# A change to a kernel

A Trainium2 kernel in raw Bass. Each change is traced through the code before it is run; then its result is given, and at the end why.

## The inputs

From the reference program:

~~~python
D_MODEL = 1024
BATCH = 1
SEQ = 512
DEPTH = 2
MEM_LEN = 256
N_EVEN = (DEPTH + 1) // 2
N_ODD = DEPTH // 2
MIX_WIDTH = D_MODEL
EPS = 1e-6
Q_BLOCK = 128
HGRN_DIM = 128
HGRN_WIDTH = MIX_WIDTH // 2
HGRN_HEADS = HGRN_WIDTH // HGRN_DIM
HGRN_CHUNK = 64
DIFF_WIDTH = MIX_WIDTH - HGRN_WIDTH
DIFF_HEADS = 4
DIFF_V_DIM = DIFF_WIDTH // DIFF_HEADS
DIFF_QK_DIM = DIFF_V_DIM // 2
FOX_WIDTH = MIX_WIDTH // 2
FOX_HEADS = 8
FOX_DIM = FOX_WIDTH // FOX_HEADS
CONV_CH = MIX_WIDTH - FOX_WIDTH
CONV_WIDTH = 31
XATTN_HEADS = 4
XATTN_DIM = D_MODEL // XATTN_HEADS
D_FF = 2816
EVEN_IN = 4 * HGRN_WIDTH + 3 * DIFF_WIDTH
EVEN_SPLITS = [HGRN_WIDTH, 2 * HGRN_WIDTH, 3 * HGRN_WIDTH, 4 * HGRN_WIDTH,
               4 * HGRN_WIDTH + DIFF_WIDTH, 4 * HGRN_WIDTH + 2 * DIFF_WIDTH]
ODD_IN = 3 * FOX_WIDTH + FOX_HEADS + 2 * CONV_CH
ODD_SPLITS = [FOX_WIDTH, 2 * FOX_WIDTH, 3 * FOX_WIDTH, 3 * FOX_WIDTH + FOX_HEADS,
              3 * FOX_WIDTH + FOX_HEADS + CONV_CH]
~~~

The reference program's inputs, by name, type and shape:

~~~text
x: float32 [1, 512, 1024]
mem: float32 [1, 256, 1024]
ffn_norm_pre: float32 [2, 2, 1024]
ffn_norm_post: float32 [2, 2, 1024]
ffn_w_gate: float32 [2, 2, 1024, 2816]
ffn_w_up: float32 [2, 2, 1024, 2816]
ffn_w_down: float32 [2, 2, 2816, 1024]
mix_norm_pre: float32 [2, 1024]
mix_norm_post: float32 [2, 1024]
even_w_in: float32 [1, 1024, 3584]
even_w_out: float32 [1, 1024, 1024]
hgrn_lb_logits: float32 [1, 512]
hgrn_norm_g: float32 [1, 512]
diff_lambda: float32 [1, 4, 64]
diff_norm_g: float32 [1, 512]
odd_w_in: float32 [1, 1024, 2568]
odd_w_out: float32 [1, 1024, 1024]
fox_f_bias: float32 [1, 8]
conv_w: float32 [1, 31, 512]
conv_b: float32 [1, 512]
conv_ln_g: float32 [1, 512]
conv_ln_b: float32 [1, 512]
xattn_norm_pre: float32 [2, 1024]
xattn_norm_post: float32 [2, 1024]
mem_norm_g: float32 [2, 1024]
xattn_w_q: float32 [2, 1024, 1024]
xattn_w_kv: float32 [2, 1024, 2048]
xattn_w_o: float32 [2, 1024, 1024]
~~~

## The kernel

This version passes the check below. Parts that the changes do not touch are left out, as marked.

~~~python
import math
from collections import Counter
import numpy as np
import concourse.bass as bass
from concourse import mybir
D = 1024
SEQ = 512
MEM = 256
FF = 2816
DEPTH = 2
assert (DEPTH + 1) // 2 == 1
P = 128
KT = D // P
TT = SEQ // P
MT = MEM // P
EPS = 1e-6
KV_GROUPS = 2 * D // 256
GC = 512
PK = 2
RAW_SLOTS = 4
# ... lines 21 to 26 stand in the diff
FF_PASSES = ((0, 6), (6, 5))
NEG = -1e30
FFN_PRE, FFN_POST, MIX_PRE, MIX_POST, X_PRE, X_POST = 0, 32, 64, 80, 96, 112
MEM_G, HGRN_G, DIFF_G, CONV_B, LN_G, LN_B, CONV_TAPS = 128, 144, 148, 152, 156, 160, 164
N_VEC = CONV_TAPS + CONV_W * CONV_T
# ... lines 32 to 34 left out
        for n, (g0, ng) in enumerate(FF_PASSES):
# ... lines 36 to 46 left out
EVEN_COLS = [("a_f", 512), ("a_q", 0), ("a_g", 1536), ("a_i", 1024), ("b_q", 2048), ("b_k", 2560), ("b_v", 3072)]
ODD_COLS = [("d_a", 1544), ("d_g", 2056), ("c_f", 1536), ("c_q", 0), ("c_k", 512), ("c_v", 1024)]
# ... lines 49 to 51 left out
def build(nc, A, out):
    f32, f32r, bf16, i8 = mybir.dt.float32, mybir.dt.float32r, mybir.dt.bfloat16, mybir.dt.int8
    ALU, ACT, AX = mybir.AluOpType, mybir.ActivationFunctionType, mybir.AxisListType
    MUL, ADD, SUB = ALU.mult, ALU.add, ALU.subtract
# ... lines 56 to 58 left out
    def place(name, shape, dt=f32, at=None, size=FLOAT):
# ... lines 60 to 64 left out
        return nc.alloc_sbuf_tensor_at(name, shape, dt, offset=at)
# ... lines 66 to 70 left out
    xhi = place("xhi", [P, KT, SEQ], f32r)
    xlo = place("xlo", [P, KT, SEQ], f32r)
    raw = place("raw", [P, RAW_SLOTS, PK, GC])
    whi = place("whi", [P, SPLIT_SLOTS, PK, GC], f32r)
    wlo = place("wlo", [P, SPLIT_SLOTS, PK, GC], f32r)
    memT = place("memT", [P, KT, MEM])
    ring_at = top[0]
    ring = place("ring", [P, 4, SEQ])
    rsb = place("rsb", [P, SEQ])
    ident = place("ident", [P, P])
    ones = place("ones", [P, P])
    vec = place("vec", [P, N_VEC])
    neg_half = place("neg_half", [P, 16])
    var = place("var", [P, 16])
    rstd = place("rstd", [P, 16])
# ... lines 86 to 100 left out
    rows = place("rows", [P, 3, P], f32, at(3072))
# ... lines 102 to 107 left out
    square_sum = place("square_sum", [P, SEQ], f32, at(11520))
    out_rows = place("out_rows", [P, TT, D], f32, at(0))
    mid_hi = place("mid_hi", [P, 12, SEQ], f32r, at(0))
    mid_lo = place("mid_lo", [P, 12, SEQ], f32r, at(6144))
# ... lines 112 to 149 left out
    PS = nc.alloc_psum_tensor("ps", [P, 8, 512], f32)
    flat = lambda t: t.rearrange("p a b -> p (a b)")
    blocks_of = lambda b0, b1: PS[:, b0:b1, :].rearrange("p a (b j) -> p (a b) j", j=P)
    def sem(name):
        return nc.alloc_semaphore(name)
    x_loaded, mem_loaded, rows_loaded, small_loaded, stored = map(sem, (
        "x_loaded", "mem_loaded", "rows_loaded", "small_loaded", "stored"))
    raw_full = [sem(f"raw_full{i}") for i in range(RAW_SLOTS)]
    hi_made, lo_made, pieces_used = map(sem, ("hi_made", "lo_made", "pieces_used"))
# ... lines 159 to 162 left out
    transposed = sem("transposed")
    h_ready, xhi_ready, xlo_ready, m_hi_ready, m_lo_ready = map(sem, (
        "h_ready", "xhi_ready", "xlo_ready", "m_hi_ready", "m_lo_ready"))
    h_squared, h_added, h_summed, ring_squared, ring_summed = map(sem, (
        "h_squared", "h_added", "h_summed", "ring_squared", "ring_summed"))
    var_ready, rstd_ready, mean_ready, spread_ready, spread_used = map(sem, (
# ... lines 169 to 175 stand in the diff
        "probsT_ready", "probsT_copied", "o_ready", "o_copied"))
    head_scaled, kv_copied = sem("head_scaled"), sem("kv_copied")
    softplus_ready, level_diff, level_exp, level_ready, level_scores, level_merged = map(sem, (
        "softplus_ready", "level_diff", "level_exp", "level_ready", "level_scores", "level_merged"))
    decay_ready, cross_ready, cross_scores, cross_copied, cum_ready, cum_hi_ready, cum_lo_ready = map(sem, (
        "decay_ready", "cross_ready", "cross_scores", "cross_copied", "cum_ready", "cum_hi_ready", "cum_lo_ready"))
# ... lines 182 to 195 stand in the diff
        return min(2 + n, 12)
    def straight(kind, ng):
# ... lines 198 to 205 left out
        return kind in ("even_in", "odd_in", "xq") or (kind == "gate_up" and arg[1] == 0)
    def gain_of(kind, l, arg):
        return {"even_in": MIX_PRE, "odd_in": MIX_PRE, "xq": X_PRE}[kind] + l * KT if kind != "gate_up" else \
            FFN_PRE + (2 * l + arg[0]) * KT
    def ends_sublayer(kind, arg):
        return kind in ("mix_out", "xo") or (kind == "down" and arg[1] == 1)
# ... lines 212 to 217 stand in the diff
            self.made, self.seen, self.last = Counter(), Counter(), None
            self.piece = self.group = 0
        def run(self, ins, s=None, n=1):
            s = self.chain if s is None else s
            self.made[s.name] += n
            ins.then_inc(s, n)
            self.last = (s, self.made[s.name])
        def own(self):
            self.eng.wait_ge(*self.last)
        def await_(self, s, n=1):
            self.seen[s.name] += n
            self.eng.wait_ge(s, self.seen[s.name])
        def release_banks(self):
# ... lines 231 to 236 stand in the diff
    def _(sp):
        sp.dma_start(x_in[:], A["x"][0].rearrange("(t p) d -> p t d", p=P)).then_inc(x_loaded, 16)
# ... lines 239 to 287 left out
        piece = 0
        for kind, l, arg, ng, np_ in STAGES:
# ... lines 290 to 303 left out
            for g in range(ng):
                for kp in range(group_pieces(kind, g, np_)):
# ... lines 306 to 312 left out
                    elif kind == "odd_in":
                        name, c0 = ODD_COLS[g]
                        w = A["odd_w_in"][l // 2]
                        src = forget_rows(w, c0) if name == "c_f" else two_rows(w, 2 * kp, c0)
                    else:
                        w = {"mix_out": A["even_w_out" if l % 2 == 0 else "odd_w_out"][l // 2],
                             "xq": A["xattn_w_q"][l], "xo": A["xattn_w_o"][l]}[kind]
                        src = two_rows(w, 2 * kp, g * GC)
# ... lines 321 to 335 stand in the diff
        g = nc.gpsimd
# ... lines 337 to 341 left out
        E.run(g.memset(ones[:], 1.0))
        E.run(g.memset(neg_half[:], -0.5))
# ... lines 344 to 352 stand in the diff
            E.run(g.iota(position[:], pattern=[[1, SEQ]], base=0, channel_multiplier=0,
# ... lines 354 to 377 left out
        def split(base):
            slot = base % RAW_SLOTS
            pool.wait_ge(hi_made, base + 1)
            pool.wait_ge(lo_made, base + RAW_SLOTS)
            g.tensor_tensor(flat(wlo[:, slot]), flat(raw[:, slot]), flat(whi[:, slot]).bitcast(f32),
                            SUB).then_inc(lo_made, 1)
        power(MT)
        def add_input_squares():
            E.await_(h_squared)
            for k in range(1, KT):
                E.await_(h_squared)
                if k > 1:
                    E.own()
                E.run(g.tensor_tensor(y[:, 0, :], y[:, 0, :], y[:, k, :], ADD), h_added)
        def add_result_squares():
            n = E.made[ring_summed.name]
            E.await_(ring_squared)
            for k in range(1, ADDED):
                E.await_(ring_squared)
# ... lines 397 to 404 left out
        for kind, l, arg, ng, np_ in STAGES:
# ... lines 406 to 430 left out
            elif kind == "odd_in":
# ... lines 432 to 440 left out
                power(TT)
                E.made[ring_summed.name] += CONV_T
# ... lines 443 to 449 stand in the diff
        a = nc.scalar.activation
        def split(base, g=0):
            slot = base % RAW_SLOTS
            act.wait_ge(raw_full[slot], 32 * (base // RAW_SLOTS + 1) + 32 * g)
            act.wait_ge(pieces_used, base + 1 + 4 * g)
            a(flat(whi[:, slot]), flat(raw[:, slot]), ACT.Copy).then_inc(hi_made, 1)
        def split_next():
# ... lines 457 to 475 stand in the diff
            E.run(a(xhi[:, k, :], y[:, k, :], ACT.Copy), xhi_ready)
        def memory_input(l):
            for k in range(KT):
                E.run(a(m_hi[l % 2][:, k, :], memT[:, k, :], ACT.Copy,
                        scale=vec[:, MEM_G + l * KT + k:MEM_G + l * KT + k + 1]), m_hi_ready)
# ... lines 481 to 524 left out
# ... lines 525 to 538 stand in the diff
                        if not (skip_split and kp == 0):
                            split(base + kp + LOOKAHEAD, g)
                    act.wait_ge(gate_scaled, n)
                    a(gate[:], gate[:], ACT.Silu).then_inc(gate_silu, 1)
                    act.wait_ge(product_ready, n)
                    a(mid_hi[:, tile, :], up[:], ACT.Copy).then_inc(mid_hi_ready, 1)
# ... lines 545 to 554 left out
                E.piece += 4 * ng
# ... lines 556 to 567 stand in the diff
                        for c in range(4):
                            E.await_(y_ready)
# ... lines 570 to 666 left out
            if kind == "xq":
# ... lines 668 to 671 left out
# ... lines 672 to 683 stand in the diff
        v = nc.vector
        def split(base, g=0):
            slot = base % RAW_SLOTS
            dve.wait_ge(hi_made, base + 1 + 4 * g)
            v.tensor_tensor(flat(wlo[:, slot]), flat(raw[:, slot]), flat(whi[:, slot]).bitcast(f32),
                            SUB).then_inc(lo_made, 1)
        def split_next():
            if E.piece + LOOKAHEAD < total_pieces:
                split(E.piece + LOOKAHEAD)
            E.piece += 1
        def variance(src, n, cols):
            E.run(v.tensor_scalar(var[:, 0:cols], src, 1.0 / n, EPS, MUL, ADD), var_ready)
        def input_stats(bank, by_token=False):
# ... lines 697 to 699 left out
            if by_token:
                dve.wait_ge(rstd_ready, E.seen[rstd_ready.name])
                E.run(v.tensor_copy(rstd_in[:], rstd[:, 0:TT]))
        def input_spread(bank):
# ... lines 704 to 741 stand in the diff
# ... lines 742 to 765 left out
            if with_kv:
                E.piece += KV_PIECES
                dve.wait_ge(lo_made, E.piece + LOOKAHEAD + RAW_SLOTS)
# ... lines 769 to 771 left out
# ... lines 772 to 778 stand in the diff
        E.run(v.tensor_scalar(vec[:, FFN_POST:FFN_POST + 32], vec[:, FFN_POST:FFN_POST + 32], 0.5, None, MUL))
# ... lines 780 to 807 left out
        def convolve(n):
            for _ in range(n):
# ... lines 810 to 817 stand in the diff
            stats = from_h(kind, arg)
            other = 4 * ((E.group + 1) % 2)
# ... lines 820 to 827 stand in the diff
                    dve.wait_ge(pieces_used, base + 4 + SPLIT_SLOTS + 4 * g)
# ... lines 829 to 852 left out
                E.group += ng
# ... lines 854 to 860 stand in the diff
# ... lines 861 to 864 left out
# ... lines 865 to 888 stand in the diff
                            E.run(v.tensor_copy(y[:, k, :], PS[:, bank + c, :]), y_ready)
# ... lines 890 to 934 left out
            if kind == "even_in":
# ... lines 936 to 955 left out
                def level_sub(n):
                    L = LEVELS[n]
# ... lines 958 to 1069 left out
            if kind == "xq":
                attention(8, lambda i: MEM, False, x_probs[l % 2],
# ... lines 1072 to 1085 stand in the diff
        mm = nc.tensor.matmul
        def three(out_ap, lh, ll, rh, rl, start, stop, skip_group_check=False):
            mm(out_ap, lh, rl, start=start, stop=False, skip_group_check=skip_group_check)
            mm(out_ap, ll, rh, start=False, stop=False, skip_group_check=skip_group_check)
            return mm(out_ap, lh, rh, start=False, stop=stop, skip_group_check=skip_group_check)
# ... lines 1091 to 1112 left out
        def spread(bank, c0=0, fresh=True, src=rstd, ready=rstd_ready):
            if fresh:
                E.await_(ready)
            for t in range(TT):
                last = mm(PS[:, bank, t * P:(t + 1) * P], src[:, c0 + t:c0 + t + 1].broadcast_to([P, P]), ident[:],
                          start=True, stop=True)
            E.run(last, spread_ready)
        def column_sums(bank, c0, tile, start, stop):
            for t in range(TT):
                last = mm(PS[:, bank, c0 + t:c0 + t + 1], tile[:, t * P:(t + 1) * P], ones[:, 0:1],
                          start=start and t == 0, stop=stop and t == TT - 1, skip_group_check=True)
            return last
# ... lines 1125 to 1137 stand in the diff
            def scores(i):
# ... lines 1139 to 1176 left out
        def weights(base, g=0):
            pe.wait_ge(lo_made, base + 1 + RAW_SLOTS + 4 * g)
        def feature_major(slot, kp, n_kp, bank, src_hi, src_lo, k_of, n=SEQ):
            for i in range(PK):
                k = k_of(kp, i)
                for c in range(4):
                    cols = slice(c * P, (c + 1) * P)
# ... lines 1184 to 1199 stand in the diff
                for t in range(tiles):
                    toks = slice(t * P, (t + 1) * P)
# ... lines 1202 to 1205 left out
        def forget_gates(slot, bank):
            w = [t[:, slot].rearrange("p a (b n) -> p (a b) n", n=P) for t in (whi, wlo)]
            for k in range(KT):
                last = three(PS[:, bank, :], w[0][:, k, :], w[1][:, k, :], xhi[:, k, :], xlo[:, k, :],
                             k == 0, k == KT - 1)
            return last
        T = nc.tensor.transpose
# ... lines 1213 to 1219 left out
        pe.wait_ge(h_ready, 1)
        n1 = CONV_TAPS - MEM_G
        n2 = CONV_W * CONV_T
# ... lines 1223 to 1229 stand in the diff
            for t in range(MT):
                last = T(memo[:, k, t * P:(t + 1) * P], mem_in[:, t, k * P:(k + 1) * P], ident[:])
# ... lines 1232 to 1247 stand in the diff
                        if kp == 0:
                            pe.wait_ge(bank_free[group % 2], group // 2 + n)
# ... lines 1250 to 1273 stand in the diff
            for g in range(straight(kind, ng)):
# ... lines 1275 to 1277 left out
                bank = 4 * (E.group % 2)
# ... lines 1279 to 1299 stand in the diff
                    E.piece += 1
                    if kind == "mix_out" and l % 2 == 1 and g == 0 and kp == 0:
                        spread(other + 1, src=var, ready=mean_ready)
                    if kind == "mix_out" and l % 2 == 1 and g == 0 and kp == 1:
                        for c in range(CONV_T):
                            E.await_(ring_squared)
# ... lines 1306 to 1308 left out
                    if kind == "mix_out" and l % 2 == 0 and g == 0 and kp == 0:
# ... lines 1310 to 1334 stand in the diff
                level_bank = 4 - b_bank
# ... lines 1336 to 1449 left out
            if kind == "xq":
# ... lines 1451 to 1460 left out
                def pv(i, o):
                    pair = i // TT
                    for m in range(2):
                        for half in range(2):
                            n = 2 * m + half
                            c = (4 * pair + n) * P
                            for kt in range(MT):
                                last = mm(o[:, n * P:(n + 1) * P], x_v[l % 2][:, kt, c:c + P], x_probs[l % 2][1][:, 2 * m + kt, :],
# ... lines 1469 to 1486 stand in the diff
          "diff_norm_g", "odd_w_in", "odd_w_out", "fox_f_bias", "conv_w", "conv_b", "conv_ln_g", "conv_ln_b",
# ... lines 1488 to 1501 left out
~~~

## The check

Each version is built for the chip and then run in the instruction-level simulator with its race detector on. The run must end, and the outputs must be finite and agree with the reference within bounds. A version can fail by a data race, a semaphore race, a deadlock, NaN or inf, wrong values, a read of memory that it has not written, or a refusal by the build. The simulator fills memory that was never written with NaN and refuses most reads of bytes that still belong to an earlier tile.

## Change 1, to the kernel above

~~~diff
--- before.py
+++ after.py
@@ -21,6 +21,7 @@
 SPLIT_SLOTS = 4
 LOOKAHEAD = 3
 HEAD = 128
+HALF = SEQ // 2
 FOX_HEADS = 8
 CONV_W = 31
 CONV_T = 4
@@ -169,7 +170,8 @@
         "var_ready", "rstd_ready", "mean_ready", "spread_ready", "spread_used"))
     gate_scaled, up_scaled, gate_silu, product_ready, mid_hi_ready, mid_lo_ready = map(sem, (
         "gate_scaled", "up_scaled", "gate_silu", "product_ready", "mid_hi_ready", "mid_lo_ready"))
-    y_tile_done, y_ready, proj_ready, v_ready, y_mixed = map(sem, ("y_tile_done", "y_ready", "proj_ready", "v_ready", "y_mixed"))
+    half_bank_done, y_ready, y_copied, proj_ready, v_ready, y_mixed = map(sem, (
+        "half_bank_done", "y_ready", "y_copied", "proj_ready", "v_ready", "y_mixed"))
     scores_ready, negmax_ready, exp_done, probs_ready = map(sem, (
         "scores_ready", "negmax_ready", "exp_done", "probs_ready"))
     probsT_ready, probsT_copied, o_ready, o_copied = map(sem, (
@@ -182,14 +184,15 @@
     sigmoid_ready, conv_ready, conv_added, conv_summed, conv_centred, conv_scaled = map(sem, (
         "sigmoid_ready", "conv_ready", "conv_added", "conv_summed", "conv_centred", "conv_scaled"))
     y_silu = sem("y_silu")
-    out_copied, odd_out_copied = sem("out_copied"), sem("odd_out_copied")
+    out_copied, last_out_copied = sem("out_copied"), sem("last_out_copied")
     STAGES = stages()
     total_pieces = sum(ng * n for _, _, _, ng, n in STAGES) - 3 * (DEPTH // 2)
     SQUARES_AT = [5, 9, 13]
     SPREAD_AT = [1, 2, 3, 4, 6, 10, 14]
     SCALED_AT = [n + 2 for n in SPREAD_AT]
     HI_AT = [n + 1 for n in SCALED_AT[:4]]
-    ADDED = 6
+    ADDED = 4
+    TOKENS = [slice(0, HALF), slice(HALF, SEQ)]
     KV_PIECES = 2 * KV_GROUPS
     A_GROUPS = 4
     def b_pieces(n):
@@ -212,6 +215,11 @@
     def post_gain(kind, l, arg):
         return {"mix_out": MIX_POST, "xo": X_POST}[kind] + l * KT if kind != "down" else \
             FFN_POST + (2 * l + arg[0]) * KT
+    def next_gain(n_stage):
+        return gain_of(*STAGES[n_stage + 1][:3]) if n_stage + 1 < len(STAGES) else None
+    def out_bank(t, group):
+        free, last = 4 * (group % 2), 4 * ((group + 1) % 2)
+        return (free, free + 2, last, free)[t]
     class Engine:
         def __init__(self, eng, chain):
             self.eng, self.chain = eng, chain
@@ -231,6 +239,8 @@
             self.eng.wait_ge(*self.last).then_inc(bank_free[self.group % 2], 1)
         def group_done(self):
             self.eng.wait_ge(pieces_used, self.piece + SPLIT_SLOTS)
+    def half_bank(bank, half, b):
+        return PS[:, bank + 2 * half + b, :].rearrange("p (a n) -> p a n", n=HALF)
     block_ctx = nc.Block()
     block = block_ctx.__enter__()
     @block.sync
@@ -321,15 +331,10 @@
                     load(piece, 0, src)
                     piece += 1
         assert piece == total_pieces
-        for i in range(2):
-            for t in range(TT):
-                if i and t % 2:
-                    sp.wait_ge(odd_out_copied, t // 2 + 1)
-                else:
-                    sp.wait_ge(out_copied, t + 1 if i == 0 else TT + t // 2 + 1)
-                sp.dma_start(out[0, t * P:(t + 1) * P, i * SEQ:(i + 1) * SEQ],
-                             out_rows[:, t, i * SEQ:(i + 1) * SEQ]).then_inc(stored, 16)
-        sp.wait_ge(stored, 16 * 2 * TT)
+        for t in range(TT):
+            sp.wait_ge(*((out_copied, t + 1) if t < TT - 1 else (last_out_copied, 1)))
+            sp.dma_start(out[0, t * P:(t + 1) * P, :], out_rows[:, t, :]).then_inc(stored, 16)
+        sp.wait_ge(stored, 16 * TT)
     @block.gpsimd
     def _(pool):
         E = Engine(pool, pool_step)
@@ -344,9 +349,9 @@
         on_diagonal(ident[:], [[-1, P]])
         E.own()
         pool.wait_ge(*E.last).then_inc(consts_ready, 1)
-        def power(n):
+        def power(n, c0=0):
             E.await_(var_ready)
-            E.run(g.tensor_tensor(rstd[:, 0:n], var[:, 0:n], neg_half[:, 0:n], ALU.pow), rstd_ready)
+            E.run(g.tensor_tensor(rstd[:, c0:c0 + n], var[:, c0:c0 + n], neg_half[:, 0:n], ALU.pow), rstd_ready)
         def make_tables():
             on_diagonal(head_sel_f[:], [[-1, FOX_HEADS], [0, P]])
             on_diagonal(ident_bf[:], [[-1, P]])
@@ -443,7 +448,8 @@
                 E.seen[ring_squared.name] += CONV_T
             elif ends_sublayer(kind, arg):
                 add_result_squares()
-                power(TT)
+                for half in range(2):
+                    power(2, 2 * half)
     @block.scalar
     def _(act):
         E = Engine(act, scalar_step)
@@ -457,19 +463,61 @@
             if E.piece + LOOKAHEAD < total_pieces:
                 split(E.piece + LOOKAHEAD)
             E.piece += 1
-        def open_input(gain):
-            for k0 in range(0, KT, 2):
-                for k in (k0, k0 + 1):
-                    E.await_(h_ready)
-                    E.run(a(xhi[:, k, :], h[:, k, :], ACT.Copy, scale=vec[:, gain + k:gain + k + 1]), xhi_ready)
-                for k in (k0, k0 + 1):
-                    E.run(a(y[:, k, :], h[:, k, :], ACT.Square), h_squared)
-            split(E.piece + LOOKAHEAD)
+        def open_pair(half, j, gain):
+            for k in (2 * j, 2 * j + 1):
+                E.await_(h_ready)
+                E.run(a(xhi[:, k, TOKENS[half]], h[:, k, TOKENS[half]], ACT.Copy,
+                        scale=vec[:, gain + k:gain + k + 1]), xhi_ready)
+        def square_pair(half, j):
+            E.run(a(y[:, 2 * j:2 * j + 2, TOKENS[half]], h[:, 2 * j:2 * j + 2, TOKENS[half]], ACT.Square), h_squared)
+        def open_second(gain):
+            for j in range(KT // 2):
+                square_pair(0, j)
+            for j in range(KT // 2):
+                open_pair(1, j, gain)
+                square_pair(1, j)
+        def close_squares(kind, bank, half):
+            for b in range(2):
+                rows = y[:, 4 + 2 * b:6 + 2 * b, TOKENS[half]]
+                if kind == "down":
+                    E.await_(y_ready)
+                    square_into_ring(rows)
+                else:
+                    if half and b:
+                        E.group_done()
+                    else:
+                        E.await_(half_bank_done)
+                    square_into_ring(half_bank(bank, half, b))
+                    E.run(a(rows, half_bank(bank, half, b), ACT.Copy), y_copied)
+        def close_sublayer(kind, bank, n, gain):
+            for _ in range(n - 3):
+                split_next()
+            close_squares(kind, bank, 0)
+            split_next()
+            split_next()
+            if gain is not None:
+                open_pair(0, 0, gain)
+            split_next()
+            if gain is not None:
+                open_pair(0, 1, gain)
+            close_squares(kind, bank, 1)
+            if kind != "down":
+                E.release_banks()
+            else:
+                E.seen[half_bank_done.name] += 3
+            if gain is not None:
+                open_pair(0, 2, gain)
+                open_pair(0, 3, gain)
+                split(E.piece + LOOKAHEAD)
+                open_second(gain)
         def square_into_ring(src):
             n = E.made[ring_squared.name]
             if n >= 4:
                 act.wait_ge(ring_summed, n - 3)
-            E.run(a(ring[:, n % 4, :], src, ACT.Square), ring_squared)
+            dst = ring[:, n % 4, :]
+            if len(src.shape) == 3:
+                dst = dst.rearrange("p (a n) -> p a n", n=HALF)
+            E.run(a(dst, src, ACT.Square), ring_squared)
         def input_hi(k, ready=None):
             if ready is not None:
                 E.await_(ready)
@@ -525,14 +573,17 @@
         for p in range(LOOKAHEAD):
             split(p)
         E.await_(vec_ready)
+        act.wait_ge(h_ready, 2 * KT)
+        for j in range(KT // 2):
+            open_pair(0, j, FFN_PRE)
+        split(LOOKAHEAD)
+        open_second(FFN_PRE)
         mids = 0
-        for kind, l, arg, ng, np_ in STAGES:
+        for n_stage, (kind, l, arg, ng, np_) in enumerate(STAGES):
             base_piece = E.piece
             early = from_h(kind, arg)
             if kind == "kv":
                 continue
-            if early:
-                open_input(gain_of(kind, l, arg))
             if kind == "gate_up":
                 def body(base, g, n, tile, skip_split=False):
                     for kp in range(4):
@@ -556,12 +607,16 @@
                 E.group += ng
                 continue
             for g in range(straight(kind, ng)):
+                bank = 4 * (E.group % 2)
+                if ends_sublayer(kind, arg) and g == 1:
+                    close_sublayer(kind, bank, np_, next_gain(n_stage))
+                    E.group += 1
+                    continue
                 for kp in range(group_pieces(kind, g, np_)):
                     if early and g == 0 and kp == 0:
                         E.piece += 1
                     else:
                         split_next()
-                bank = 4 * (E.group % 2)
                 name = column_name(kind, g)
                 if kind in ("mix_out", "xo", "down"):
                     if ends_sublayer(kind, arg):
@@ -672,12 +727,9 @@
                 E.own()
                 for k in range(4, KT):
                     input_hi(k)
-        act.wait_ge(transposed, KT + 2 + 1)
-        for t in range(TT):
-            E.run(a(out_rows[:, t, 0:SEQ], PS[:, 2 * t, :], ACT.Copy), out_copied)
-        for t in range(0, TT, 2):
-            act.wait_ge(transposed, KT + 2 + 1 + t + 1)
-            E.run(a(out_rows[:, t, SEQ:], PS[:, 2 * t + 1, :], ACT.Copy), out_copied)
+        for t in range(TT - 1):
+            act.wait_ge(transposed, KT + 2 + t + 1)
+            E.run(a(out_rows[:, t, :], flat(PS[:, out_bank(t, E.group):out_bank(t, E.group) + 2, :]), ACT.Copy), out_copied)
     @block.vector
     def _(dve):
         E = Engine(dve, vector_step)
@@ -704,38 +756,96 @@
             E.await_(spread_ready)
             E.run(v.tensor_copy(rsb[:], PS[:, bank + 1, :]), spread_used)
             E.own()
-        def input_lo(k, gain=None):
+        def input_lo(k):
             E.await_(xhi_ready)
-            if gain is None:
-                E.run(v.tensor_tensor(xlo[:, k, :], y[:, k, :], xhi[:, k, :].bitcast(f32), SUB), xlo_ready)
-            else:
-                E.run(v.scalar_tensor_tensor(out=xlo[:, k, :], in0=h[:, k, :], scalar=vec[:, gain + k:gain + k + 1],
-                                             in1=xhi[:, k, :].bitcast(f32), op0=MUL, op1=SUB), xlo_ready)
+            E.run(v.tensor_tensor(xlo[:, k, :], y[:, k, :], xhi[:, k, :].bitcast(f32), SUB), xlo_ready)
+        def open_lo(half, j, gain):
+            toks = TOKENS[half]
+            for k in (2 * j, 2 * j + 1):
+                E.await_(xhi_ready)
+                E.run(v.scalar_tensor_tensor(out=xlo[:, k, toks], in0=h[:, k, toks],
+                                             scalar=vec[:, gain + k:gain + k + 1],
+                                             in1=xhi[:, k, toks].bitcast(f32), op0=MUL, op1=SUB), xlo_ready)
         def memory_lo(l):
             for k in range(KT):
                 E.await_(m_hi_ready)
                 c = MEM_G + l * KT + k
                 E.run(v.scalar_tensor_tensor(out=m_lo[:, k, :], in0=memT[:, k, :], scalar=vec[:, c:c + 1],
                                              in1=m_hi[l % 2][:, k, :].bitcast(f32), op0=MUL, op1=SUB), m_lo_ready)
-        def close_sublayer(kind, l, arg, bank, next_gain):
-            E.await_(ring_summed, 8)
-            variance(PS[:, bank, 0:TT], D, TT)
-            E.seen[rstd_ready.name] += 1
-            E.await_(spread_ready)
+        def close_sublayer(kind, l, arg, bank, n, next_gain):
             gain = post_gain(kind, l, arg)
-            for k0 in range(0, KT, 2):
-                scaled = []
-                for k in (k0, k0 + 1):
-                    E.run(v.tensor_tensor(y[:, k, :], y[:, k, :], PS[:, (bank + 5) % 8, :], MUL),
-                          spread_used if k == KT - 1 else None)
-                    scaled.append(E.last)
-                for k, done in zip((k0, k0 + 1), scaled):
-                    dve.wait_ge(*done)
-                    E.run(v.scalar_tensor_tensor(out=h[:, k, :], in0=y[:, k, :], scalar=vec[:, gain + k:gain + k + 1],
-                                                 in1=h[:, k, :], op0=MUL, op1=ADD), h_ready)
-                if next_gain is not None:
-                    input_lo(k0, next_gain)
-                    input_lo(k0 + 1, next_gain)
+            opens = next_gain is not None
+            def evict(half):
+                if kind != "down":
+                    return
+                for b in range(2):
+                    if half and b:
+                        E.group_done()
+                    else:
+                        E.await_(half_bank_done)
+                    rows = y[:, 4 + 2 * b:6 + 2 * b, TOKENS[half]]
+                    E.run(v.tensor_tensor(rows, half_bank(bank, half, b), rows, ADD), y_ready)
+            def half_variance(half):
+                E.await_(ring_summed, 6 if half == 0 else 2)
+                E.run(v.tensor_scalar(var[:, 2 * half:2 * half + 2], PS[:, bank + 2 * half, 0:2], 1.0 / D, EPS,
+                                      MUL, ADD), var_ready)
+                E.seen[rstd_ready.name] += 1
+            scaled = {}
+            def scale(half, j):
+                if j == 0:
+                    E.await_(spread_ready)
+                rows = y[:, 2 * j:2 * j + 2, TOKENS[half]]
+                by = PS[:, bank + 2 * half + 1, 0:HALF].unsqueeze(1).broadcast_to([P, 2, HALF])
+                E.run(v.tensor_tensor(rows, rows, by, MUL), spread_used if j == KT // 2 - 1 else None)
+                scaled[half, j] = E.last
+            def add(half, j):
+                dve.wait_ge(*scaled[half, j])
+                for k in (2 * j, 2 * j + 1):
+                    hk = h[:, k, TOKENS[half]]
+                    E.run(v.scalar_tensor_tensor(out=hk, in0=y[:, k, TOKENS[half]],
+                                                 scalar=vec[:, gain + k:gain + k + 1], in1=hk, op0=MUL, op1=ADD), h_ready)
+            def lo(half, j):
+                if opens:
+                    open_lo(half, j, next_gain)
+            for _ in range(n - 3):
+                split_next()
+            evict(0)
+            half_variance(0)
+            split_next()
+            scale(0, 0)
+            scale(0, 1)
+            add(0, 0)
+            split_next()
+            add(0, 1)
+            lo(0, 0)
+            split_next()
+            lo(0, 1)
+            evict(1)
+            if kind == "down":
+                E.release_banks()
+            else:
+                E.seen[half_bank_done.name] += 3
+            scale(0, 2)
+            scale(0, 3)
+            add(0, 2)
+            add(0, 3)
+            half_variance(1)
+            lo(0, 2)
+            lo(0, 3)
+            if opens:
+                split(E.piece + LOOKAHEAD)
+            scale(1, 0)
+            scale(1, 1)
+            add(1, 0)
+            add(1, 1)
+            lo(1, 0)
+            scale(1, 2)
+            add(1, 2)
+            lo(1, 1)
+            scale(1, 3)
+            add(1, 3)
+            lo(1, 2)
+            lo(1, 3)
         def attention(n_steps, nk_of, differential, buffers=fox_probs, meanwhile=None, with_kv=False):
             probs, _ = buffers
             for i in range(n_steps + 1):
@@ -772,7 +882,7 @@
         E.run(v.tensor_reduce(out=lam[:, 0:2], in_=lam_in[:, 0:4:2, :], axis=AX.X, op=ADD), lam_exp)
         for k in range(KT):
             E.await_(transposed)
-            E.run(v.tensor_copy(h[:, k, :], PS[:, k, :]), h_ready)
+            E.run(v.tensor_copy(h[:, k, :], PS[:, k, :]), h_ready, 2)
         E.await_(transposed)
         E.run(v.tensor_copy(vec[:], PS[:, 0, 0:N_VEC]))
         E.own()
@@ -810,8 +920,11 @@
                 next(conv_left, None)
         for p in range(LOOKAHEAD):
             split(p)
-        for k in range(KT):
-            input_lo(k, FFN_PRE)
+        for half in range(2):
+            for j in range(KT // 2):
+                open_lo(half, j, FFN_PRE)
+            if half == 0:
+                split(LOOKAHEAD)
         mids = 0
         for n_stage, (kind, l, arg, ng, np_) in enumerate(STAGES):
             base_piece = E.piece
@@ -820,8 +933,9 @@
             if kind == "gate_up":
                 def body(base, g, n, tile, with_stats=False, bank=0):
                     for kp in range(4):
-                        split(base + kp + LOOKAHEAD, g)
-                        if kp == 0 and with_stats:
+                        if not (with_stats and kp == 0):
+                            split(base + kp + LOOKAHEAD, g)
+                        if kp == 2 and with_stats:
                             input_stats(other)
                     if with_stats:
                         input_spread(other)
@@ -854,7 +968,6 @@
                 continue
             if kind == "kv":
                 continue
-            first_bank = 4 * (E.group % 2)
             if kind == "odd_in":
                 E.run(v.memset(u[:, :, 0:U0], 0.0))
             if kind == "even_in":
@@ -865,24 +978,25 @@
             for g in range(straight(kind, ng)):
                 bank = 4 * (E.group % 2)
                 name = column_name(kind, g)
+                if ends_sublayer(kind, arg) and g == 1:
+                    close_sublayer(kind, l, arg, bank, np_, next_gain(n_stage))
+                    E.group += 1
+                    continue
                 for kp in range(group_pieces(kind, g, np_)):
-                    split_next()
                     if stats and g == 0 and kp == 0:
+                        E.piece += 1
+                    else:
+                        split_next()
+                    if stats and g == 0 and kp == 2:
                         input_stats(other, kind != "xq")
                     if kind == "odd_in" and g >= 3:
                         convolve(5 if g < 5 else 2)
                 if stats and g == 0:
                     input_spread(other)
                 if kind in ("down", "mix_out", "xo"):
-                    by_tile = ends_sublayer(kind, arg) and g == 1
-                    if not by_tile:
-                        E.group_done()
+                    E.group_done()
                     for c in range(4):
                         k = 4 * g + c
-                        if by_tile and c < 3:
-                            E.await_(y_tile_done)
-                        elif by_tile:
-                            E.group_done()
                         if kind == "down" and arg[1] == 1:
                             E.run(v.tensor_tensor(y[:, k, :], PS[:, bank + c, :], y[:, k, :], ADD), y_ready)
                         else:
@@ -1072,14 +1186,9 @@
                           lambda i: input_lo(i - TT - 3) if i >= TT + 3 else None)
                 for k in range(2, KT):
                     input_lo(k)
-            if ends_sublayer(kind, arg):
-                nxt = next(((k2, l2, a2) for k2, l2, a2, _, _ in STAGES[n_stage + 1:]), None)
-                close_sublayer(kind, l, arg, first_bank, gain_of(*nxt) if nxt else None)
-        E.seen[transposed.name] += 1
-        for t in range(TT):
-            E.await_(transposed)
-            if t % 2:
-                E.run(v.tensor_copy(out_rows[:, t, SEQ:], PS[:, 2 * t + 1, :]), odd_out_copied)
+        E.await_(transposed, TT)
+        E.run(v.tensor_copy(out_rows[:, TT - 1, :], flat(PS[:, out_bank(3, E.group):out_bank(3, E.group) + 2, :])),
+              last_out_copied)
     @block.tensor
     def _(pe):
         E = Engine(pe, None)
@@ -1125,13 +1234,99 @@
         def square_sums(bank, c0):
             E.await_(ring_squared)
             E.run(column_sums(bank, c0, ring[:, E.made[ring_summed.name] % 4, :], True, True), ring_summed)
-        unread = [False, False]
-        def wait_banks(group):
+        unread = [0, 0]
+        def wait_read(group):
+            if unread[group % 2]:
+                E.await_(spread_used, unread[group % 2])
+                unread[group % 2] = 0
+        def wait_evicted(group):
             if group >= 2:
                 pe.wait_ge(bank_free[group % 2], group // 2)
-            if unread[group % 2]:
-                E.await_(spread_used)
-                unread[group % 2] = False
+        def wait_banks(group):
+            wait_evicted(group)
+            wait_read(group)
+        def half_piece(slot, kp, out_of, src_hi, src_lo, half, starts, stop, by_bank=False):
+            toks = TOKENS[half]
+            for c, i in [(c, i) for c in range(4) for i in range(PK)] if by_bank else \
+                    [(c, i) for i in range(PK) for c in range(4)]:
+                k = 2 * kp + i
+                cols = slice(c * P, (c + 1) * P)
+                last = three(out_of(c, half), whi[:, slot, i, cols], wlo[:, slot, i, cols],
+                             src_hi[:, k, toks], src_lo[:, k, toks], starts(c, half) and k == 0, stop and i == PK - 1,
+                             skip_group_check=True)
+                if by_bank and i == PK - 1 and c % 2 and (c, half) != (3, 1):
+                    E.run(last, half_bank_done)
+            return last
+        def result_sums(kind, bank, half):
+            if half == 0:
+                E.made[ring_summed.name] += ADDED
+                pe.wait_ge(ring_summed, E.made[ring_summed.name])
+                E.seen[ring_squared.name] += ADDED
+            E.await_(ring_squared, 2)
+            if kind != "down":
+                E.await_(y_copied, 2)
+            n = E.made[ring_summed.name]
+            tiles = [square_sum[:, TOKENS[half]]] + [ring[:, (n + b) % 4, TOKENS[i]] for b in range(2) for i in range(2)]
+            for j, tile in enumerate(tiles):
+                for t in range(2):
+                    last = mm(PS[:, bank + 2 * half, t:t + 1], tile[:, t * P:(t + 1) * P], ones[:, 0:1],
+                              start=j == 0 and t == 0, stop=j == len(tiles) - 1 and t == 1, skip_group_check=True)
+            E.run(last, ring_summed, 2)
+        def result_spread(bank, half):
+            E.await_(rstd_ready)
+            for t in range(2):
+                last = mm(PS[:, bank + 2 * half + 1, t * P:(t + 1) * P],
+                          rstd[:, 2 * half + t:2 * half + t + 1].broadcast_to([P, P]), ident[:], start=True, stop=True)
+            E.run(last, spread_ready)
+            unread[bank // 4] += 1
+        def last_group(kind, bank, n_kp, src_hi, src_lo, ready):
+            packed = lambda c, half: half_bank(bank, half, c // 2)[:, c % 2, :]
+            starts = lambda c, half: c % 2 == 0
+            base, lead = E.piece, n_kp - SPLIT_SLOTS
+            def piece(kp, half):
+                return half_piece((base + kp) % SPLIT_SLOTS, kp, packed, src_hi, src_lo, half, starts, kp == n_kp - 1,
+                                  kp == n_kp - 1)
+            for kp in range(n_kp):
+                weights(base + kp)
+                ready(kp)
+                piece(kp, 0)
+                if kp < lead:
+                    piece(kp, 1).then_inc(pieces_used, 1)
+            for kp in range(lead, n_kp):
+                piece(kp, 1).then_inc(pieces_used, 1)
+                if kp == lead:
+                    result_sums(kind, bank, 0)
+                if kp == lead + 1:
+                    result_spread(bank, 0)
+            E.piece += n_kp
+            E.group += 1
+        def first_group(ended):
+            base, bank, other = E.piece, 4 * (E.group % 2), 4 * ((E.group + 1) % 2)
+            ready = E.seen[xlo_ready.name] - 2 * KT
+            columns = lambda c, half: PS[:, bank + c, TOKENS[half]]
+            starts = lambda c, half: half == 0
+            for half in range(2):
+                for kp in range(4):
+                    if half == 0:
+                        weights(base + kp)
+                    pe.wait_ge(xlo_ready, ready + KT * half + 2 * kp + 2)
+                    last = half_piece((base + kp) % SPLIT_SLOTS, kp, columns, xhi, xlo, half, starts, kp == 3)
+                    if half:
+                        last.then_inc(pieces_used, 1)
+                    if half == 0 and kp == 0 and ended is not None:
+                        result_sums(ended, other, 1)
+                    if half == 0 and kp == 1 and ended is not None:
+                        result_spread(other, 1)
+                    if half and kp == 2:
+                        wait_evicted(E.group + 1)
+                        E.await_(h_added, KT - 1)
+                        E.run(column_sums(other, 0, y[:, 0, :], True, True), h_summed)
+                    if half and kp == 3:
+                        wait_read(E.group + 1)
+                        spread(other + 1)
+                        unread[(E.group + 1) % 2] = 1
+            E.piece += 4
+            E.group += 1
         def attention(n_steps, qk, blocks, pv, buffers=fox_probs, meanwhile=None, kv_layer=None, first=None):
             probs, _ = buffers
             e0 = E.seen[exp_done.name]
@@ -1184,16 +1379,6 @@
                     last = three(PS[:, bank + c, 0:n], whi[:, slot, i, cols], wlo[:, slot, i, cols],
                                  src_hi[:, k, :], src_lo[:, k, :], kp + i == 0, kp == n_kp - 1 and i == PK - 1)
             return last
-        def last_piece(slot, kp, bank, src_hi, src_lo, k_of):
-            for c in range(4):
-                cols = slice(c * P, (c + 1) * P)
-                for i in range(PK):
-                    k = k_of(kp, i)
-                    last = three(PS[:, bank + c, :], whi[:, slot, i, cols], wlo[:, slot, i, cols],
-                                 src_hi[:, k, :], src_lo[:, k, :], False, i == PK - 1)
-                if c < 3:
-                    E.run(last, y_tile_done)
-            return last
         def token_major(slot, kp, n_kp, bank, src_hi, src_lo, tiles):
             for i in range(PK):
                 k = 2 * kp + i
@@ -1223,7 +1408,7 @@
         T(PS[:, 0, 0:P], rows[:, 0, :], ident[:])
         T(PS[:, 0, P:P + n1], rows[0:n1, 1, :], ident[0:n1, 0:n1])
         E.run(T(PS[:, 0, CONV_TAPS:CONV_TAPS + n2], rows[0:n2, 2, :], ident[0:n2, 0:n2]), transposed)
-        pe.wait_ge(h_ready, KT)
+        pe.wait_ge(h_ready, 2 * KT)
         E.await_(mem_scaled, MT)
         memo = PS[:, 4:8, :].rearrange("p a (b j) -> p (a b) j", j=MEM)
         for k in range(KT):
@@ -1232,16 +1417,18 @@
         E.run(last, transposed)
         E.await_(memT_ready)
         E.seen[rstd_ready.name] += 1
-        mids = 0
+        mids, ended = 0, None
         for kind, l, arg, ng, np_ in STAGES:
             stats = from_h(kind, arg)
             if kind == "kv":
                 continue
-            if stats or kind in ("mix_out", "xo"):
+            if stats:
+                E.seen[xlo_ready.name] += 2 * KT
+            elif kind in ("mix_out", "xo"):
                 E.seen[xlo_ready.name] += KT
             x_ready = E.seen[xlo_ready.name] - KT
             if kind == "gate_up":
-                def body(base, g, group, n, with_stats=False):
+                def body(base, g, group, n):
                     bank = 4 * (group % 2)
                     for kp in range(4):
                         weights(base + kp, g)
@@ -1250,24 +1437,20 @@
                         pe.wait_ge(xlo_ready, x_ready + 2 * kp + 2)
                         slot = (base + kp) % SPLIT_SLOTS
                         feature_major(slot, kp, 4, bank, xhi, xlo, lambda a_, b_: 2 * a_ + b_).then_inc(pieces_used, 1)
-                        if with_stats and kp == 2:
-                            input_sums(group)
-                        if with_stats and kp == 3:
-                            spread(4 * ((group + 1) % 2) + 1)
-                            unread[(group + 1) % 2] = True
-                def input_sums(group):
-                    wait_banks(group + 1)
-                    E.await_(h_added, KT - 1)
-                    E.run(column_sums(4 * ((group + 1) % 2), 0, y[:, 0, :], True, True), h_summed)
                 first = straight_groups(ng)
                 for q in range(first):
-                    wait_banks(E.group + q)
-                    body(E.piece + 4 * q, 0, E.group + q, 0, stats and q == 0)
+                    wait_banks(E.group)
+                    if stats and q == 0:
+                        first_group(ended)
+                    else:
+                        body(E.piece, 0, E.group, 0)
+                        E.piece += 4
+                        E.group += 1
                 with pe.Fori(0, (ng - first) // 2) as i:
                     for q in range(2):
-                        body(E.piece + 4 * (first + q), 2 * i, E.group + first + q, i)
-                E.piece += 4 * ng
-                E.group += ng
+                        body(E.piece + 4 * q, 2 * i, E.group + q, i)
+                E.piece += 4 * (ng - first)
+                E.group += ng - first
                 continue
             if kind == "down":
                 m0, mids = mids, mids + np_
@@ -1279,21 +1462,28 @@
                 other = 4 * ((E.group + 1) % 2)
                 name = column_name(kind, g)
                 n_kp = group_pieces(kind, g, np_)
+                if stats and g == 0:
+                    first_group(ended)
+                    continue
+                if ends_sublayer(kind, arg) and g == 1:
+                    if kind == "down":
+                        last_group(kind, bank, n_kp, mid_hi, mid_lo, lambda kp: pe.wait_ge(mid_lo_ready, m0 + kp + 1))
+                    else:
+                        last_group(kind, bank, n_kp, xhi, xlo, lambda kp: pe.wait_ge(xlo_ready, x_ready + 2 * kp + 2))
+                    ended = kind
+                    continue
                 if kind == "mix_out" and l % 2 == 1 and g == 0:
                     E.await_(conv_added, CONV_T - 1)
                     E.run(column_sums(other, 0, ring[:, 0, :], True, True), conv_summed)
                 for kp in range(n_kp):
                     weights(E.piece)
                     slot = E.piece % SPLIT_SLOTS
-                    by_tile = ends_sublayer(kind, arg) and g == 1 and kp == n_kp - 1
                     if kind == "down":
                         pe.wait_ge(mid_lo_ready, m0 + kp + 1)
-                        last = last_piece(slot, kp, bank, mid_hi, mid_lo, lambda a_, b_: 2 * a_ + b_) if by_tile else \
-                            feature_major(slot, kp, n_kp, bank, mid_hi, mid_lo, lambda a_, b_: 2 * a_ + b_)
+                        last = feature_major(slot, kp, n_kp, bank, mid_hi, mid_lo, lambda a_, b_: 2 * a_ + b_)
                     else:
                         pe.wait_ge(xlo_ready, x_ready + (KT if name == "c_f" else 2 * kp + 2))
-                        last = last_piece(slot, kp, bank, xhi, xlo, lambda a_, b_: 2 * a_ + b_) if by_tile else \
-                            forget_gates(slot, bank) if name == "c_f" else \
+                        last = forget_gates(slot, bank) if name == "c_f" else \
                             token_major(slot, kp, 4, bank, xhi, xlo, TT) if name in TOKEN_MAJOR else \
                             feature_major(slot, kp, 4, bank, xhi, xlo, lambda a_, b_: 2 * a_ + b_)
                     last.then_inc(pieces_used, 1)
@@ -1310,25 +1500,7 @@
                         square_sums(other, 0)
                     if kind == "mix_out" and l % 2 == 0 and g == 0 and kp == 1:
                         spread(other + 1)
-                    if stats and g == 0 and kp == 2:
-                        wait_banks(E.group + 1)
-                        E.await_(h_added, KT - 1)
-                        E.run(column_sums(other, 0, y[:, 0, :], True, True), h_summed)
-                    if stats and g == 0 and kp == 3:
-                        spread(other + 1)
-                        unread[(E.group + 1) % 2] = True
                 E.group += 1
-            if ends_sublayer(kind, arg):
-                E.made[ring_summed.name] += ADDED
-                pe.wait_ge(ring_summed, E.made[ring_summed.name])
-                column_sums(other, 0, square_sum[:], True, False)
-                E.seen[ring_squared.name] += ADDED
-                for k in range(ADDED, KT):
-                    E.await_(ring_squared)
-                    E.run(column_sums(other, 0, ring[:, E.made[ring_summed.name] % 4, :], False, k == KT - 1),
-                          ring_summed)
-                spread(bank + 1)
-                unread[bank // 4] = True
             if kind == "even_in":
                 base = E.piece
                 b_bank = 4 * (E.group % 2)
@@ -1469,18 +1641,26 @@
                                           start=kt == 0, stop=kt == MT - 1)
                     return last
                 attention(8, qk, lambda i: [(m, kt) for m in range(2) for kt in range(MT)], pv, x_probs[l % 2])
-        h0 = KT * 4 * DEPTH
-        for k in range(4):
-            pe.wait_ge(h_ready, h0 + k + 1)
-            for t in range(TT):
-                last = T(PS[:, 2 * t, k * P:(k + 1) * P], h[:, k, t * P:(t + 1) * P], ident[:])
+        last_bank = 4 * ((E.group + 1) % 2)
+        h0 = 2 * KT * 4 * DEPTH
+        def to_rows(t, k):
+            return T(PS[:, out_bank(t, E.group) + k // 4, k % 4 * P:(k % 4 + 1) * P], h[:, k, t * P:(t + 1) * P], ident[:])
+        result_sums(ended, last_bank, 1)
+        wait_evicted(E.group)
+        pe.wait_ge(h_ready, h0 + KT)
+        for t in range(2):
+            for k in range(KT):
+                last = to_rows(t, k)
+            E.run(last, transposed)
+        result_spread(last_bank, 1)
+        pe.wait_ge(out_copied, 1)
+        for k in range(KT):
+            pe.wait_ge(h_ready, h0 + KT + k + 1)
+            last = to_rows(2, k)
+            if k == KT - 1:
+                E.run(last, transposed)
+            last = to_rows(3, k)
         E.run(last, transposed)
-        pe.wait_ge(h_ready, h0 + KT)
-        E.await_(spread_used)
-        for t in range(TT):
-            for k in range(4):
-                last = T(PS[:, 2 * t + 1, k * P:(k + 1) * P], h[:, 4 + k, t * P:(t + 1) * P], ident[:])
-            E.run(last, transposed)
     block_ctx.__exit__(None, None, None)
 INPUTS = ["x", "mem", "ffn_norm_pre", "ffn_norm_post", "ffn_w_gate", "ffn_w_up", "ffn_w_down",
           "mix_norm_pre", "mix_norm_post", "even_w_in", "even_w_out", "hgrn_norm_g", "diff_lambda",
~~~

### Trace

1. The hunks, in order.
- `HALF = 256`; semaphore `y_tile_done` becomes `half_bank_done` and `y_copied`; `last_out_copied` replaces `odd_out_copied`.
- `ADDED` goes from 6 to 4; `TOKENS` holds the two token halves; `next_gain`, `out_bank` and `half_bank` are added.
- Sync: one store per token tile, using `out_copied` and `last_out_copied`.
- Pool: `power(n, c0)`, called twice per sublayer on two columns of `rstd` and `var`.
- Scalar: `open_input` becomes `open_pair`, `square_pair`, `open_second`; `close_squares` and `close_sublayer` touch `xhi`, `y`, `ring`, PSUM, `h_squared`, `y_copied`.
- Scalar loop and tail: inputs open early; rows leave from `out_bank`.
- Vector: `open_lo`, a halved `close_sublayer`, `h_ready` in twos at the start, moved `input_stats`.
- Tensor: `half_piece`, `result_sums`, `result_spread`, `last_group`, `first_group`, and a new tail.

2. Do packed halves accumulate properly in PSUM? In `last_group`, bank `bank + 2*half + b` holds two 256-column tiles, and only `c % 2 == 0` starts at k = 0. The Trainium skill's PSUM page states that the first-matmul flag clears bits for the whole bank, and that an unflagged matmul overwrites where the bit is clear. So c = 0 clears, and c = 1 overwrites and then adds. In `first_group`, half 0 clears and half 1 overwrites columns 256 to 511. This closes.

3. Split slots with four held pieces. For `mix_out`, n_kp = 4 and lead = 0. The scalar engine does one `split_next`, which splits base+3. That needs `pieces_used` to cover only the pieces before base, so the tensor engine can run all of half 0. Splitting base+4 needs `piece(0, 1)`, which precedes `result_sums`; base+5 needs `piece(1, 1)`, which precedes `result_spread`. By then scalar has posted its two half-0 squares and vector has its `half_variance(0)` inputs. No cycle appears here.

4. `half_bank_done` rises at (c, half) = (1,0), (3,0), (1,1), and the last bank is covered by `pieces_used` through `group_done`. The engine that does not evict adds 3 to its seen count. Closed.

5. `ring_summed` per sublayer: Pool 4 (lines 397 to 404 are left out, but the tensor engine waits for `ADDED`), then 2 and 2, total 8. Vector awaits 6 and 2. With n = 4 the ring slots are 0 and 1, with n = 6 they are 2 and 3, matching `n % 4` on scalar. `rstd_ready` and `var_ready` each count two per sublayer on every user. Closed.

6. Does `open_pair(0, 0)` overwrite `xhi` while `xo` still reads it? It writes tokens 0 to 255. All half-0 matmuls are finished when `half_bank_done` reaches its second step, and the remaining matmuls read tokens 256 to 511. Half 1 is opened after `group_done`. Closed.

7. `h_ready`: 16 at the start and 16 per sublayer. Before the last of eight sublayers it is 16 + 7*16 = 128, and `h0 = 2 * KT * 4 * DEPTH` = 128. Half 0 is done at 136 and half 1 adds one per k. Closed. In `scale`, only one input lies in PSUM, which is legal on the vector engine.

8. `h_squared`: who consumes the new increments? Old scalar code wrote `y[:, k, :]` whole and incremented once per k, so count k+1 meant tiles 0 to k were complete. New scalar code runs
`a(y[:, 2 * j:2 * j + 2, TOKENS[half]], h[...], ACT.Square), h_squared`.
The order from `open_second` is half 0 for j = 0, 1, 2, 3 (counts 1 to 4), then half 1 for j = 0, 1, 2, 3 (counts 5 to 8). Tiles 0 and 1, tokens 256 to 511, are complete only at count 5; tiles 2 and 3 at 6; tiles 6 and 7 at 8.

9. The consumer is Pool's `add_input_squares`, which is printed and lies outside every hunk. The Pool hunks at old lines 344 and 443 carry the same offset of 5, so nothing between them changed length, and no hunk touches it. It does `E.await_(h_squared)`, then for k from 1 to 7 another `E.await_(h_squared)` and
`g.tensor_tensor(y[:, 0, :], y[:, 0, :], y[:, k, :], ADD)`.
By hand:
- k = 1 waits for count 2 and touches all 512 tokens of tiles 0 and 1. Their upper half is written by the squares that bring counts 5.
- k = 2 waits for 3, tile 2 upper needs 6.
- k = 4 waits for 5, tile 4 upper needs 7.
- k = 6 waits for 7, tile 6 upper needs 8.
- k = 7 waits for 8, which is enough.
The totals agree (eight and eight), so there is no hang.

10. Is there another order between Pool's k = 1 add and scalar's `square_pair(1, 0)`? Pool's waits inside the function are only `h_squared` and its own `h_added`. Scalar's `open_pair(1, 0)` waits on `h_ready` and nothing from Pool. At the first stage `act.wait_ge(h_ready, 2 * KT)` has already passed, and scalar goes on freely to write `y[:, 0:2, 256:512]` while Pool reads and writes `y[:, 0, 256:512]`. No printed wait joins them. The calls to this function lie in left-out lines 406 to 430, but no printed signal gives Pool the half-1 squares before count 5.

11. Consequences of the same place. Pool may read `y` bytes not yet squared: unwritten or stale at the first stage, vector's scaled values at later ones. There vector's `scale(1, 0)` can also meet Pool's write. Scalar's later write can erase partial sums, giving bad variance. Which bytes `y` overlays first is in left-out placement lines.

12. Remaining places: `spread_used` is owed twice for the ended banks, and `wait_read` awaits 2 before `spread(other + 1)`. In the tail, tile 3 reuses the free pair only after `out_copied` 1, and `result_spread` follows tile 1. Both close.

13. Weighing: the missing order between Pool's full-width adds and scalar's half-width squares is present at the first input and at every later one. With a race detector on, it should be met as a data race on `y`, ahead of wrong values or NaN, which depend on timing. No refusal or deadlock was found before it. The forecast is a data race.

Verdict before the run: it fails with a data race (chance of passing: 4 in 100).

### Result

The version read memory that it had not written, or went out of bounds.

~~~text
RuntimeError: Attempt to read data for sbuf tensor y_50 (id: 7) accessed memory that's potentially conflicting with
  - x_in_84 (line 66, 
~~~

## Trying a fix

Steps 8 to 11 found it. The read of `y_50` is likely Pool's first add, admitted at count 2 of `h_squared`: `y` tokens 256 to 511 still belong to `x_in_84` until counts 5 to 8. Line 66 belongs to `x_in_84`; the message is cut there.

~~~diff
--- before.py
+++ after.py
@@ -389,7 +389,6 @@
         power(MT)
         def add_input_squares():
-            E.await_(h_squared)
+            E.await_(h_squared, KT)
             for k in range(1, KT):
-                E.await_(h_squared)
                 if k > 1:
                     E.own()
~~~

Count 8 follows every half-width square, so each full-width add finds its tiles whole. The totals stay eight `h_squared` and seven `h_added`. The squares wait on nothing that the adds produce: the second spread comes in half 0 of `first_group`, before the tensor engine awaits `h_added`, so no cycle appears. The remaining risk is a second fault hidden behind this one, in the tail, the bank counts or left-out lines. Chance of passing: 77 in 100.

The patched version passed the check.

The pass bears out that Pool's early adds caused the refusal; the patched version was not run on a chip. How much of `y` shares bytes with `x_in` stands in left-out placement lines, so the extent that the try gives is inferred; the message shows only that the two overlap. The patch cures the fault with more order than needed: the first add needs count 5 of `h_squared`, and the patch asks for 8, so the adds for k = 1 to 5 no longer overlap the last squares of half 1. The halved squares and everything else in the change stay. The printed lines show no other place to mend.

## Why change 1 failed

Before the change each `h_squared` step covered one whole tile, so Pool's count of k + 1 covered every byte that its add of tile k read. The code settles the rule: where no other wait gives the order, a count must cover every byte that its consumer touches, and equal totals do not show that it does.

A chip (not run) lacks that order too: Pool may sum stale bytes, and scalar's later square may overwrite tokens 256 to 511 of the sum in tile 0.

The trace in hindsight. Steps 8 to 10 found the cause, with correct counts. Step 13 went wrong: "it should be met as a data race on `y`, ahead of wrong values or NaN". It ranked the race without asking which check the first bad access meets.

Step 11 already had Pool reading "`y` bytes not yet squared: unwritten or stale at the first stage". The printed rule of the check says that the simulator refuses most reads of bytes that still belong to an earlier tile and fills unwritten memory with NaN. If Pool's read comes before scalar's half-1 square, that read is stopped before the second access of the race exists. The overlay of `y` on `x_in`, which the message shows, is why the refusal names `x_in_84`.

At count 2 scalar still had two half-0 squares and two `xhi` copies to run before `square_pair(1, 0)`, which makes the early read likely.

The race named in step 10 is the same missing order; the patched version does not have it, since Pool waits for all eight squares before its first add.

To carry over. When a producer's steps change from whole tiles to token halves, recount for every consumer which bytes each semaphore value covers, even when the totals agree. If the first use reads a buffer's bytes while they still belong to an earlier tile, expect the memory check, which refuses most such reads, to stop it before its race with the buffer's own later write is reported.
